# Control flow around the MoE overflow tiles: seven conditional blocks in a row rearranged as a nest

A Trainium2 kernel in Tile, reviewed for correctness before it was run.

## The reference

~~~python
import math
import jax, jax.numpy as jnp
from jax import lax
import numpy as np
D_MODEL = 1024
BATCH = 1
SEQ = 512
DEPTH = 2
F32 = jnp.float32
NEG = -1e30
LN_EPS = 1e-5
RMS_EPS = 1e-6
DN_ALPHA = (2.0 * DEPTH) ** 0.25
DN_BETA = (8.0 * DEPTH) ** -0.25
A_HEADS = 4
A_DK = 128
A_DV = 128
A_CHUNK = 64
A_KW = A_HEADS * A_DK
A_VW = A_HEADS * A_DV
B_WIDTH = 512
B_GROUP = 16
B_GROUPS = B_WIDTH // B_GROUP
B_STATE = 64
DT_MIN = 1e-3
DT_MAX = 1e-1
HEAD_DIM = 64
C_HEADS = 8
C_KV = 2
WINDOW = 128
D_HEADS = 8
D_KV = 2
MOBA_BLOCK = 256
MOBA_TOPK = 3
MOBA_QCHUNK = 64
C_QW = C_HEADS * HEAD_DIM
C_KVW = C_KV * HEAD_DIM
D_QW = D_HEADS * HEAD_DIM
D_KVW = D_KV * HEAD_DIM
EV_IN = 2 * A_KW + 2 * A_VW + B_WIDTH
EV_MIX = A_VW + B_WIDTH
OD_IN = C_QW + 2 * C_KVW + D_QW + 2 * D_KVW
OD_MIX = C_QW + D_QW
N_GROUPS = 4
EXP_PER_GROUP = 4
N_EXPERTS = N_GROUPS * EXP_PER_GROUP
EXP_HIDDEN = 256
EXP_TOPK = 2
kernel_name = 'hybrid_hgrn2_s5_swa_moba_hmoe'
def split_cols(p, widths):
    outs, start = [], 0
    for w in widths:
        outs.append(p[..., start:start + w])
        start += w
    return outs
def layer_norm(x, g, b):
    xf = x.astype(F32)
    mu = jnp.mean(xf, axis=-1, keepdims=True)
    var = jnp.mean(jnp.square(xf - mu), axis=-1, keepdims=True)
    return ((xf - mu) * lax.rsqrt(var + LN_EPS) * g.astype(F32) + b.astype(F32)).astype(x.dtype)
def hgrn2_mixer(q, f_logit, inp, gate, lower_bound, norm_g):
    Bsz, L, _ = q.shape
    n = L // A_CHUNK
    def heads(t, d):
        return t.astype(F32).reshape(Bsz, n, A_CHUNK, A_HEADS, d).transpose(0, 3, 1, 2, 4)
    lb = lower_bound.astype(F32)
    f = lb + (1.0 - lb) * jax.nn.sigmoid(f_logit.astype(F32))
    qh = heads(jax.nn.silu(q.astype(F32)), A_DK)
    kh = heads(1.0 - f, A_DK)
    lf = heads(jnp.log(f), A_DK)
    vh = heads(inp, A_DV)
    b = jnp.cumsum(lf, axis=3)
    b_last = b[:, :, :, -1:, :]
    q_dec = qh * jnp.exp(b)
    k_inv = kh * jnp.exp(-b)
    k_tail = kh * jnp.exp(b_last - b)
    causal = jnp.tril(jnp.ones((A_CHUNK, A_CHUNK), dtype=bool))
    att = jnp.where(causal, jnp.einsum('bhnck,bhnsk->bhncs', q_dec, k_inv), 0.0)
    o_intra = jnp.einsum('bhncs,bhnsv->bhncv', att, vh)
    d_state = jnp.einsum('bhnsk,bhnsv->bhnkv', k_tail, vh)
    chunk_decay = jnp.exp(b_last[:, :, :, 0, :])
    def step(S, xs):
        dec, ds = xs
        return dec[..., None] * S + ds, S
    S0 = jnp.zeros((Bsz, A_HEADS, A_DK, A_DV), F32)
    _, S_prev = lax.scan(step, S0, (jnp.moveaxis(chunk_decay, 2, 0), jnp.moveaxis(d_state, 2, 0)))
    S_prev = jnp.moveaxis(S_prev, 0, 2)
    o = o_intra + jnp.einsum('bhnck,bhnkv->bhncv', q_dec, S_prev)
    o = o * lax.rsqrt(jnp.mean(o * o, axis=-1, keepdims=True) + RMS_EPS)
    o = o.transpose(0, 2, 3, 1, 4).reshape(Bsz, L, A_VW)
    return (o * norm_g.astype(F32) * jax.nn.silu(gate.astype(F32))).astype(q.dtype)
def s5_mixer(u, a_re, a_im, log_dt, b_re, b_im, c_re, c_im, d_skip, w_glu):
    Bsz, L, _ = u.shape
    uf = u.astype(F32)
    ug = uf.reshape(Bsz, L, B_GROUPS, B_GROUP)
    dt = jnp.exp(log_dt.astype(F32))[:, None]
    ar, ai = a_re.astype(F32), a_im.astype(F32)
    mag = jnp.exp(dt * ar)
    abar_re, abar_im = mag * jnp.cos(dt * ai), mag * jnp.sin(dt * ai)
    den = ar * ar + ai * ai
    xr, xi = abar_re - 1.0, abar_im
    fr = (xr * ar + xi * ai) / den
    fi = (xi * ar - xr * ai) / den
    br, bi = b_re.astype(F32), b_im.astype(F32)
    bbar_re = fr[..., None] * br - fi[..., None] * bi
    bbar_im = fr[..., None] * bi + fi[..., None] * br
    drive_re = jnp.einsum('blgn,gpn->blgp', ug, bbar_re)
    drive_im = jnp.einsum('blgn,gpn->blgp', ug, bbar_im)
    a_full_re = jnp.broadcast_to(abar_re, drive_re.shape)
    a_full_im = jnp.broadcast_to(abar_im, drive_re.shape)
    def combine(e1, e2):
        a1r, a1i, b1r, b1i = e1
        a2r, a2i, b2r, b2i = e2
        return (a1r * a2r - a1i * a2i, a1r * a2i + a1i * a2r,
                a2r * b1r - a2i * b1i + b2r, a2r * b1i + a2i * b1r + b2i)
    _, _, h_re, h_im = lax.associative_scan(combine, (a_full_re, a_full_im, drive_re, drive_im), axis=1)
    y = (jnp.einsum('blgp,gnp->blgn', h_re, c_re.astype(F32))
         - jnp.einsum('blgp,gnp->blgn', h_im, c_im.astype(F32)))
    y = jax.nn.gelu(y.reshape(Bsz, L, B_WIDTH) + d_skip.astype(F32) * uf)
    z = jnp.einsum('blc,cf->blf', y, w_glu.astype(F32))
    return (z[..., :B_WIDTH] * jax.nn.sigmoid(z[..., B_WIDTH:])).astype(u.dtype)
def sliding_window_attention(q, k, v, sinks):
    Bsz, L, _ = q.shape
    nb = L // WINDOW
    G = C_HEADS // C_KV
    scale = HEAD_DIM ** -0.5
    qb = q.astype(F32).reshape(Bsz, nb, WINDOW, C_KV, G, HEAD_DIM) * scale
    kb = k.astype(F32).reshape(Bsz, nb, WINDOW, C_KV, HEAD_DIM)
    vb = v.astype(F32).reshape(Bsz, nb, WINDOW, C_KV, HEAD_DIM)
    prev = lambda t: jnp.concatenate([jnp.zeros_like(t[:, :1]), t[:, :-1]], axis=1)
    kk = jnp.concatenate([prev(kb), kb], axis=2)
    vv = jnp.concatenate([prev(vb), vb], axis=2)
    s = jnp.einsum('bnqhgd,bnkhd->bnhgqk', qb, kk)
    qpos = jnp.arange(WINDOW)[:, None] + WINDOW
    kpos = jnp.arange(2 * WINDOW)[None, :]
    band = (kpos <= qpos) & (qpos - kpos < WINDOW)
    first = (jnp.arange(nb) == 0)[:, None, None] & (kpos < WINDOW)[None]
    valid = band[None] & ~first
    s = jnp.where(valid[None, :, None, None], s, NEG)
    sink = sinks.astype(F32).reshape(C_KV, G)[None, None, :, :, None, None]
    m = jnp.maximum(jnp.max(s, axis=-1, keepdims=True), sink)
    p = jnp.exp(s - m)
    denom = jnp.sum(p, axis=-1, keepdims=True) + jnp.exp(sink - m)
    o = jnp.einsum('bnhgqk,bnkhd->bnqhgd', p / denom, vv)
    return o.reshape(Bsz, L, C_QW).astype(q.dtype)
def moba_attention(q, k, v):
    Bsz, L, _ = q.shape
    Lp = -(-L // MOBA_BLOCK) * MOBA_BLOCK
    nb = Lp // MOBA_BLOCK
    G = D_HEADS // D_KV
    scale = HEAD_DIM ** -0.5
    pad = ((0, 0), (0, Lp - L), (0, 0))
    qh = (jnp.pad(q.astype(F32), pad) * scale).reshape(Bsz, Lp, D_HEADS, HEAD_DIM).transpose(0, 2, 1, 3)
    kh = jnp.pad(k.astype(F32), pad).reshape(Bsz, Lp, D_KV, HEAD_DIM).transpose(0, 2, 1, 3)
    vh = jnp.pad(v.astype(F32), pad).reshape(Bsz, Lp, D_KV, HEAD_DIM).transpose(0, 2, 1, 3)
    kblk = kh.reshape(Bsz, D_KV, nb, MOBA_BLOCK, HEAD_DIM)
    vblk = vh.reshape(Bsz, D_KV, nb, MOBA_BLOCK, HEAD_DIM)
    qblk = qh.reshape(Bsz, D_KV, G, nb, MOBA_BLOCK, HEAD_DIM)
    causal = jnp.tril(jnp.ones((MOBA_BLOCK, MOBA_BLOCK), dtype=bool))
    s_own = jnp.where(causal, jnp.einsum('bhgnqd,bhnkd->bhgnqk', qblk, kblk), NEG)
    m_own = jnp.max(s_own, axis=-1)
    p_own = jnp.exp(s_own - m_own[..., None])
    l_own = jnp.sum(p_own, axis=-1).reshape(Bsz, D_HEADS, Lp)
    acc_own = jnp.einsum('bhgnqk,bhnkd->bhgnqd', p_own, vblk).reshape(Bsz, D_HEADS, Lp, HEAD_DIM)
    m_own = m_own.reshape(Bsz, D_HEADS, Lp)
    k_mean = jnp.mean(kblk, axis=3)
    cur_blk = jnp.arange(Lp) // MOBA_BLOCK
    past = jnp.arange(nb)[None, :] < cur_blk[:, None]
    gate = jnp.einsum('bhgtd,bhnd->bhgtn', qh.reshape(Bsz, D_KV, G, Lp, HEAD_DIM), k_mean)
    gate = jnp.where(past, gate, NEG).reshape(Bsz, D_HEADS, Lp, nb)
    n_sel = min(MOBA_TOPK, nb)
    _, sel = lax.top_k(gate, n_sel)
    sel_valid = sel < cur_blk[None, None, :, None]
    nc = Lp // MOBA_QCHUNK
    def chunks(t):
        return jnp.moveaxis(t.reshape(Bsz, D_HEADS, nc, MOBA_QCHUNK, *t.shape[3:]), 2, 0)
    bi = jnp.arange(Bsz)[:, None, None, None]
    hi = (jnp.arange(D_HEADS) // G)[None, :, None, None]
    def sel_chunk(args):
        qc, ic, vc, mo, lo, ao = args
        kg = kblk[bi, hi, ic]
        vg = vblk[bi, hi, ic]
        s = jnp.where(vc[..., None, None] if vc.ndim == 3 else vc[..., None],
                      jnp.einsum('bhqd,bhqsnd->bhqsn', qc, kg), NEG)
        m = jnp.maximum(mo, jnp.max(s, axis=(-2, -1)))
        p = jnp.exp(s - m[..., None, None])
        corr = jnp.exp(mo - m)
        l = lo * corr + jnp.sum(p, axis=(-2, -1))
        acc = ao * corr[..., None] + jnp.einsum('bhqsn,bhqsnd->bhqd', p, vg)
        return acc / l[..., None]
    out = lax.map(sel_chunk, (chunks(qh), chunks(sel), chunks(sel_valid),
                              chunks(m_own), chunks(l_own), chunks(acc_own)))
    out = jnp.moveaxis(out, 0, 2).reshape(Bsz, D_HEADS, Lp, HEAD_DIM).transpose(0, 2, 1, 3)
    return out.reshape(Bsz, Lp, D_QW)[:, :L].astype(q.dtype)
def hier_moe(x, w_group, b_group, w_expert, b_expert, w_gate_up, w_down):
    Bsz, L, D = x.shape
    xt = x.reshape(Bsz * L, D)
    g_prob = jax.nn.softmax((xt @ w_group).astype(F32) + b_group.astype(F32), axis=-1)
    g_top, g_idx = lax.top_k(g_prob, 1)
    e_logits = ((xt @ w_expert).astype(F32) + b_expert.astype(F32)).reshape(-1, N_GROUPS, EXP_PER_GROUP)
    e_in = jnp.take_along_axis(e_logits, g_idx[:, :, None], axis=1)[:, 0]
    e_top, e_idx = lax.top_k(e_in, EXP_TOPK)
    w_sel = jax.nn.softmax(e_top, axis=-1) * g_top
    eid = g_idx * EXP_PER_GROUP + e_idx
    gates = jnp.einsum('tk,tke->te', w_sel, jax.nn.one_hot(eid, N_EXPERTS, dtype=F32))
    y = jnp.zeros((Bsz * L, D), F32)
    for g in range(N_GROUPS):
        sl = slice(g * EXP_PER_GROUP, (g + 1) * EXP_PER_GROUP)
        hu = jnp.einsum('td,edf->tef', xt, w_gate_up[sl])
        h = jax.nn.silu(hu[..., :EXP_HIDDEN]) * hu[..., EXP_HIDDEN:]
        h = h * gates[:, sl, None].astype(h.dtype)
        y = y + jnp.einsum('tef,efd->td', h, w_down[sl])
    return y.reshape(Bsz, L, D).astype(x.dtype)
def setup_inputs(seed: int = 0) -> dict:
    key = jax.random.key(seed)
    ks = iter(jax.random.split(key, 48))
    nrm = lambda shape, s: jax.random.normal(next(ks), shape, F32) * s
    D = D_MODEL
    NEV = (DEPTH + 1) // 2
    NOD = DEPTH // 2
    sd = D ** -0.5
    x = nrm((BATCH, SEQ, D), 1.0)
    hgrn_lb_logits = nrm((DEPTH + 1, A_KW), 0.1)
    ev_w_in = jnp.concatenate([
        nrm((NEV, D, A_KW), sd),
        nrm((NEV, D, A_KW), sd),
        nrm((NEV, D, A_VW), sd * DN_BETA),
        nrm((NEV, D, A_VW), sd),
        nrm((NEV, D, B_WIDTH), sd * DN_BETA),
    ], axis=-1)
    ev_a_norm = 1.0 + nrm((NEV, A_VW), 0.02)
    ev_s5_a_re = -0.5 * jnp.exp(nrm((NEV, B_GROUPS, B_STATE), 0.02))
    ev_s5_a_im = math.pi * jnp.arange(B_STATE, dtype=F32) + nrm((NEV, B_GROUPS, B_STATE), 0.02)
    ev_s5_log_dt = jax.random.uniform(next(ks), (NEV, B_GROUPS), F32,
                                      minval=math.log(DT_MIN), maxval=math.log(DT_MAX))
    ev_s5_b_re = nrm((NEV, B_GROUPS, B_STATE, B_GROUP), (2.0 * B_GROUP) ** -0.5)
    ev_s5_b_im = nrm((NEV, B_GROUPS, B_STATE, B_GROUP), (2.0 * B_GROUP) ** -0.5)
    ev_s5_c_re = nrm((NEV, B_GROUPS, B_GROUP, B_STATE), (2.0 * B_STATE) ** -0.5)
    ev_s5_c_im = nrm((NEV, B_GROUPS, B_GROUP, B_STATE), (2.0 * B_STATE) ** -0.5)
    ev_s5_d = nrm((NEV, B_WIDTH), 1.0)
    ev_s5_w_glu = nrm((NEV, B_WIDTH, 2 * B_WIDTH), B_WIDTH ** -0.5)
    ev_w_out = nrm((NEV, EV_MIX, D), EV_MIX ** -0.5 * DN_BETA)
    od_w_in = jnp.concatenate([
        nrm((NOD, D, C_QW), sd), nrm((NOD, D, C_KVW), sd), nrm((NOD, D, C_KVW), sd * DN_BETA),
        nrm((NOD, D, D_QW), sd), nrm((NOD, D, D_KVW), sd), nrm((NOD, D, D_KVW), sd * DN_BETA),
    ], axis=-1)
    od_sinks = nrm((NOD, C_HEADS), 1.0)
    od_w_out = nrm((NOD, OD_MIX, D), OD_MIX ** -0.5 * DN_BETA)
    ln1_g = 1.0 + nrm((DEPTH, D), 0.02)
    ln1_b = nrm((DEPTH, D), 0.02)
    moe_w_group = nrm((DEPTH, D, N_GROUPS), sd)
    moe_b_group = nrm((DEPTH, N_GROUPS), 0.01)
    moe_w_expert = nrm((DEPTH, D, N_EXPERTS), sd)
    moe_b_expert = nrm((DEPTH, N_EXPERTS), 0.01)
    moe_w_gate_up = nrm((DEPTH, N_EXPERTS, D, 2 * EXP_HIDDEN), sd * DN_BETA)
    moe_w_down = nrm((DEPTH, N_EXPERTS, EXP_HIDDEN, D), EXP_HIDDEN ** -0.5 * DN_BETA)
    ln2_g = 1.0 + nrm((DEPTH, D), 0.02)
    ln2_b = nrm((DEPTH, D), 0.02)
    return {'x': x, 'hgrn_lb_logits': hgrn_lb_logits, 'ev_w_in': ev_w_in, 'ev_a_norm': ev_a_norm,
            'ev_s5_a_re': ev_s5_a_re, 'ev_s5_a_im': ev_s5_a_im, 'ev_s5_log_dt': ev_s5_log_dt,
            'ev_s5_b_re': ev_s5_b_re, 'ev_s5_b_im': ev_s5_b_im, 'ev_s5_c_re': ev_s5_c_re,
            'ev_s5_c_im': ev_s5_c_im, 'ev_s5_d': ev_s5_d, 'ev_s5_w_glu': ev_s5_w_glu,
            'ev_w_out': ev_w_out, 'od_w_in': od_w_in, 'od_sinks': od_sinks, 'od_w_out': od_w_out,
            'ln1_g': ln1_g, 'ln1_b': ln1_b, 'moe_w_group': moe_w_group, 'moe_b_group': moe_b_group,
            'moe_w_expert': moe_w_expert, 'moe_b_expert': moe_b_expert, 'moe_w_gate_up': moe_w_gate_up,
            'moe_w_down': moe_w_down, 'ln2_g': ln2_g, 'ln2_b': ln2_b}
def reference(x, hgrn_lb_logits, ev_w_in, ev_a_norm, ev_s5_a_re, ev_s5_a_im, ev_s5_log_dt,
              ev_s5_b_re, ev_s5_b_im, ev_s5_c_re, ev_s5_c_im, ev_s5_d, ev_s5_w_glu, ev_w_out,
              od_w_in, od_sinks, od_w_out, ln1_g, ln1_b, moe_w_group, moe_b_group, moe_w_expert,
              moe_b_expert, moe_w_gate_up, moe_w_down, ln2_g, ln2_b):
    lower_bounds = jnp.cumsum(jax.nn.softmax(hgrn_lb_logits.astype(F32), axis=0), axis=0)
    for layer in range(DEPTH):
        j = layer // 2
        if layer % 2 == 0:
            proj = jnp.einsum('bld,df->blf', x, ev_w_in[j])
            q_a, f_a, i_a, g_a, u_b = split_cols(proj, [A_KW, A_KW, A_VW, A_VW, B_WIDTH])
            y_a = hgrn2_mixer(q_a, f_a, i_a, g_a, lower_bounds[layer], ev_a_norm[j])
            y_b = s5_mixer(u_b, ev_s5_a_re[j], ev_s5_a_im[j], ev_s5_log_dt[j], ev_s5_b_re[j],
                           ev_s5_b_im[j], ev_s5_c_re[j], ev_s5_c_im[j], ev_s5_d[j], ev_s5_w_glu[j])
            mix = jnp.einsum('blf,fd->bld', jnp.concatenate([y_a, y_b], axis=-1), ev_w_out[j])
        else:
            proj = jnp.einsum('bld,df->blf', x, od_w_in[j])
            q_c, k_c, v_c, q_d, k_d, v_d = split_cols(proj, [C_QW, C_KVW, C_KVW, D_QW, D_KVW, D_KVW])
            y_c = sliding_window_attention(q_c, k_c, v_c, od_sinks[j])
            y_d = moba_attention(q_d, k_d, v_d)
            mix = jnp.einsum('blf,fd->bld', jnp.concatenate([y_c, y_d], axis=-1), od_w_out[j])
        x = layer_norm(DN_ALPHA * x + mix.astype(x.dtype), ln1_g[layer], ln1_b[layer])
        ffn = hier_moe(x, moe_w_group[layer], moe_b_group[layer], moe_w_expert[layer],
                       moe_b_expert[layer], moe_w_gate_up[layer], moe_w_down[layer])
        x = layer_norm(DN_ALPHA * x + ffn, ln2_g[layer], ln2_b[layer])
    return x
_drawn_inputs = setup_inputs
def setup_inputs(seed=0):
    import zlib
    import numpy as np
    out = dict(_drawn_inputs(seed))
    spreads = {}
    factors = {'hgrn_lb_logits': 8.0,
     'ev_a_norm': 87.797,
     'ev_s5_a_re': 64.0,
     'ev_s5_a_im': 64.0,
     'ev_s5_log_dt': 64.0,
     'ev_s5_b_re': 64.0,
     'ev_s5_b_im': 64.0,
     'ev_s5_c_re': 64.0,
     'ev_s5_c_im': 64.0,
     'od_sinks': 152.086,
     'moe_b_group': 64.0,
     'moe_w_expert': 2.774,
     'moe_b_expert': 200.0,
     'ev_s5_d': 6.844,
     'ev_s5_w_glu': 6.137}
    for name, (base, spread) in spreads.items():
        noise = np.random.default_rng([zlib.crc32(name.encode()), seed]).standard_normal(out[name].shape)
        drawn = base * np.exp(spread * noise) if base else spread * noise
        out[name] = __import__('jax').numpy.asarray(drawn.astype(out[name].dtype))
    for name, factor in factors.items():
        out[name] = (out[name] * factor).astype(out[name].dtype)
    return out
~~~

## The kernel before

This version passed the check below.

Parts that the change does not touch are left out, as marked.

~~~python
from contextlib import ExitStack
from itertools import islice
import concourse.bass as bass
import concourse.tile as tile
from concourse import mybir
from concourse.masks import make_identity
F32 = mybir.dt.float32
F32R = mybir.dt.float32r
BF = mybir.dt.bfloat16
I32 = mybir.dt.int32
U8 = mybir.dt.uint8
AF = mybir.ActivationFunctionType
ALU = mybir.AluOpType
AX = mybir.AxisListType
PSUM = bass.MemoryType.PSUM
DRAM = bass.MemoryType.DRAM
MUL, ADD, SUB = ALU.mult, ALU.add, ALU.subtract
L = 512
D = 1024
KD = D // 128
NT = L // 128
ALPHA = 4.0 ** 0.25
NEXP = 16
NOV = 7
NTILE = NEXP + NOV
ORD = [4 * (i % 4) + i // 4 for i in range(NEXP)]
TURN = [ORD.index(e) for e in range(NEXP)] + list(range(NEXP, NTILE))
NUNIT = 13
AHEAD = 6
HGY = 7
PSP = ()
YB = 1, 2, 2, 5, 0
NTMP = 64
NPREP = 8
NTAB = 6
NFIRST = 4
SPT = 1
PRE = 3
NSP = 2
EARLY = 6
OUTP = False
XQ, HQ = 2, 0
QCS = 0, 1
QD0, QD1, WO0, WO1 = 3, 1.2, 44, 1.6
RINT = 12582912.0
ALL = slice(None)
# ... lines 47 to 95 left out
class Stream:
# ... lines 97 to 105 left out
    def load_upto(self, u, extra=True):
        lim = len(self.units) if self.limit is None else self.limit
        while self.nl < min(u + 1, lim):
            load, can = self.units[self.nl]
            T = self.T
            ex = extra and can and T.rx is not None and self.inx < 4
            t = T.rx.tile([128, 2048], F32, name="rx") if ex else T.unit(F32)
            self.inx += ex
            load(t)
            self.raw[self.nl] = t, ex
            self.nl += 1
    def split_upto(self, c):
# ... lines 118 to 132 left out
class Trunk:
    def __init__(self, tc, ctx, ins, out, dbg=None):
        self.tc, self.nc, self.I, self.out, self.dbg = tc, tc.nc, ins, out, dbg or {}
        pool = lambda name, **k: ctx.enter_context(tc.tile_pool(name=name, **k))
# ... lines 137 to 145 left out
    def acc(self):
        return self.ps.tile([128, 512], F32, name="acc", bufs=4)
    def sd(self):
        return self.ps.tile([128, 512], F32, name="sd", bufs=2)
    def tp(self):
        return self.ps.tile([128, 512], F32, name="tp", bufs=2)
    def unit(self, dt):
        return self.up.tile([128, 2048], dt, name="u")
# ... lines 154 to 169 left out
    def consts(self):
        nc, c = self.nc, self.cst
        self.idf = c.tile([128, 128], F32, name="idf")
        make_identity(nc, self.idf)
        self.eps_ln = c.tile([128, 1], F32, name="epsln")
        nc.vector.memset(self.eps_ln, 1e-5)
        self.eps_rms = c.tile([128, 1], F32, name="epsrms")
        nc.vector.memset(self.eps_rms, 1e-6)
        self.x1d = self.dr.tile([L, D], F32, name="x1d")
        self.x2d = self.dr.tile([L, D], F32, name="x2d")
        self.yd = self.dr.tile([L, D], F32, name="yd")
    def consts2(self):
        nc, c = self.nc, self.cst
        self.lt = c.tile([128, 128], BF, name="lt")
        self.iof = c.tile([128, 128], F32, name="iof")
        f = c.tile([128, 128], F32, name="ltf")
# ... lines 186 to 189 left out
        self.onesf = c.tile([128, 128], F32, name="onesf")
        nc.gpsimd.memset(self.onesf, 1.0)
        self.ones = c.tile([128, 128], BF, name="ones")
# ... lines 193 to 195 left out
        iop = c.tile([128, 1], F32, name="iop")
        nc.gpsimd.iota(iop, pattern=[[0, 1]], base=0, channel_multiplier=1,
                       allow_small_or_imprecise_dtypes=True)
        bid = c.tile([128, 4], F32, name="bid")
        nc.gpsimd.iota(bid, pattern=[[128, 4]], base=-8192, channel_multiplier=0,
                       allow_small_or_imprecise_dtypes=True)
        self.b128 = c.tile([128, 4], F32, name="b128")
        nc.gpsimd.tensor_scalar(self.b128, bid, 8192.0, None, op0=ADD)
        self.Q = c.tile([128, 8, 5], BF, name="Q")
        nc.gpsimd.tensor_copy(self.Q[:, :, 0], iop.to_broadcast([128, 8]))
        nc.gpsimd.tensor_copy(self.Q[:, :, 1].rearrange("p (a k) -> p a k", k=2), bid.unsqueeze(2).to_broadcast([128, 4, 2]))
        self.io16 = c.tile([128, 4, 4], F32, name="io16")
        nc.gpsimd.tensor_copy(self.io16, self.iof[:, 0:4].unsqueeze(1).to_broadcast([128, 4, 4]))
        self.rm8 = c.tile([128, 16, 8], F32, name="rm8")
        nc.gpsimd.memset(self.rm8, 1.0)
        nc.gpsimd.memset(self.rm8[:, :, 0:1], 0.0)
        self.one16 = c.tile([128, 16], F32, name="one16")
        nc.gpsimd.memset(self.one16, 1.0)
    def lnparams(self, g, b, q):
        nc = self.nc
        gt = self.mo.tile([128, D], F32, name="lng", bufs=1)
        bt = self.mo.tile([128, D], F32, name="lnb", bufs=1)
# ... lines 218 to 220 left out
    def rsqrt_steps(self, z, var, n, pool, eps=1e-5, of=1):
        V = self.nc.vector
        t = lambda nm, dt=F32: pool.tile([128, n], dt, name="rq" + nm, bufs=4)
# ... lines 224 to 242 left out
    def rsqrt(self, var, n, pool, eps=1e-5):
        z = pool.tile([128, n], F32, name="rqy", bufs=4)
# ... lines 245 to 352 left out
    def even(self, x):
        nc, tc, I = self.nc, self.tc, self.I
        with ExitStack() as es:
            pj = es.enter_context(tc.tile_pool(name="pj", bufs=1))
            e5 = es.enter_context(ExitStack())
            self.s5 = e5.enter_context(tc.tile_pool(name="s5", bufs=1))
            self.new_xT()
# ... lines 360 to 371 left out
            V = pj.tile([128, NT, 512], F32, name="V")
            U = pj.tile([128, 16, 4, 2, 16], F32, name="U")
            F = pj.tile([128, 4, 512], F32, name="F")
            Q = pj.tile([128, 4, 512], F32, name="Q")
            G = pj.tile([128, NT, 512], F32, name="G")
# ... lines 377 to 386 left out
            def values():
# ... lines 388 to 392 left out
                W = [self.chunk(c["v"] + i, 1 - i) for i in range(2)]
# ... lines 394 to 400 left out
                for i in range(2, 4):
                    W = self.chunk(c["v"] + i)
# ... lines 403 to 434 left out
            self.hg = es.enter_context(tc.tile_pool(name="hg", bufs=1))
# ... lines 436 to 440 left out
    def hgrn_bounds(self, pj):
        nc, s5 = self.nc, self.s5
        V, lg = nc.vector, self.lbl
        mx = s5.tile([128, 4], F32, name="lbm")
# ... lines 445 to 451 left out
        lb = self.lb = s5.tile([128, 4], F32, name="lb")
        V.tensor_mul(lb, lg[:, 0, :], mx)
        om = self.om = s5.tile([128, 4], F32, name="lbo")
        V.tensor_scalar(om, lb, -1.0, 1.0, op0=MUL, op1=ADD)
        self.dec = pj.tile([128, 4, 8], F32, name="dec")
    def hgrn_f(self, F, Q, pj):
        nc, V = self.nc, self.nc.vector
        A, B = [self.unit(F32).rearrange("p (h t) -> p h t", h=4) for _ in range(2)]
# ... lines 460 to 480 left out
    def hgrn_main(self, V, G):
        nc, hg, I = self.nc, self.hg, self.I
        ng = hg.tile([128, 512], F32, name="ng")
        nc.gpsimd.dma_start(ng, I["ev_a_norm"].to_broadcast([128, 512]))
        cmf = hg.tile([128, 128], F32, name="cmf")
# ... lines 486 to 489 left out
        cm = hg.tile([128, 4, 128], U8, name="cm")
        nc.gpsimd.tensor_copy(cm, cmf.unsqueeze(1).to_broadcast([128, 4, 128]))
        atm, ktz = [], []
        for i in range(2):
            a = hg.tile([128, 4, 128], F32, name=f"atm{i}")
            nc.gpsimd.memset(a, 0.0)
            atm.append(a)
            k = hg.tile([128, 2, 4, 128], F32, name=f"ktz{i}")
            nc.gpsimd.memset(k, 0.0)
            ktz.append(k)
        zb = hg.tile([1, 512], BF, name="zb")
        nc.gpsimd.memset(zb, 0.0)
        S = []
        for h in range(4):
            z = hg.tile([128, 128], F32, name=f"S{h}", bufs=3)
            nc.gpsimd.memset(z, 0.0)
            S.append(z)
        ms = self.ms = hg.tile([128, NT, 4], F32, name="ms")
# ... lines 508 to 521 left out
        for tt in range(NT):
            k, a = ktz[tt % 2], atm[tt % 2]
            prev = []
            for hh in range(2):
# ... lines 526 to 530 left out
                for c in range(2):
                    for h in (2 * hh, 2 * hh + 1):
# ... lines 533 to 536 left out
                        ns = hg.tile([128, 128], F32, name=f"S{h}", bufs=3)
# ... lines 538 to 553 left out
            sq = hg.tile([128, 512], F32, name="sq", bufs=2)
# ... lines 555 to 578 left out
    def s5_first(self):
        nc, s5, I = self.nc, self.s5, self.I
        self.a16 = []
        for nm in ("re", "im"):
            t = s5.tile([16, 2, 64], F32, name="a" + nm)
            nc.sync.dma_start(t, I["ev_s5_a_" + nm][0].rearrange("(g r) p -> r g p", g=2))
            self.a16.append(t)
        self.ld = s5.tile([16, 2], F32, name="ld")
        nc.sync.dma_start(self.ld, I["ev_s5_log_dt"][0].rearrange("(g r) -> r g", g=2))
    def s5_loads(self):
# ... lines 589 to 591 left out
        for nm in ("re", "im"):
            t = s5.tile([128, 16, 16], F32, name="b" + nm)
# ... lines 594 to 597 left out
        for nm in ("re", "im"):
            cn = s5.tile([128, 2, 2, 64], F32, name="cn" + nm)
# ... lines 600 to 602 left out
        self.lgt = s5.tile([12, 128], F32, name="lblg")
        q.dma_start(self.lgt, I["hgrn_lb_logits"].rearrange("r (h k) -> (r h) k", h=4))
        self.dsk = s5.tile([128, 512], F32, name="dsk")
        q.dma_start(self.dsk, I["ev_s5_d"].to_broadcast([128, 512]))
    def s5_clear(self):
        G, s5 = self.nc.gpsimd, self.s5
        self.EPs = [[s5.tile([128, 4, 5, 2, 16], F32, name=f"EP{j}{i}") for i in range(2)] for j in range(2)]
        self.VT = [s5.tile([128, 4, 4, 2, 16], F32, name=f"VT{i}") for i in range(2)]
        self.MM = s5.tile([128, 4, 4, 32], F32, name="MM")
        self.R4 = s5.tile([128, 4, 128], F32, name="R4")
        self.H = [s5.tile([128, 4, 128], F32, name=f"H{i}") for i in range(2)]
        self.BB = [s5.tile([128, 16, 2, 16], F32, name=f"BB{i}") for i in range(2)]
# ... lines 615 to 618 left out
    def s5_consts(self):
        G, s5 = self.nc.gpsimd, self.s5
        self.dp = s5.tile([128, 16, 2, 16], F32, name="dp")
        G.tensor_copy(self.dp.rearrange("c r g n -> c g r n"), self.dsk.rearrange("c (g r n) -> c g r n", g=2, n=16))
        self.rm = s5.tile([128, 512], F32, name="dsk")
        G.memset(self.rm, 1.0)
        G.memset(self.rm.rearrange("p (c t) -> p c t", t=64)[:, :, 0:1], 0.0)
    def s5_transposes(self):
# ... lines 627 to 629 left out
        self.lbl = s5.tile([128, 3, 4], F32, name="lbl")
        nc.scalar.copy(self.lbl, tp[:, 64:76].rearrange("p (r h) -> p r h", r=3))
        self.C = []
        for i in range(2):
# ... lines 634 to 636 left out
            c = s5.tile([128, 16, 16], F32, name=f"c{i}")
            nc.scalar.copy(c, tp[:, :256].rearrange("p (r n) -> p r n", n=16))
            self.C.append(c)
    def s5_prep(self):
        nc, s5, I = self.nc, self.s5, self.I
        V = nc.vector
        lb16 = s5.tile([16, 2, 64], F32, name="dtb")
# ... lines 644 to 647 left out
        par = s5.tile([128, 3, 16], F32, name="par")
# ... lines 649 to 651 left out
        def kept():
            n[0] += 1
            return s5.tile([128, 16], F32, name=f"p{n[0]}")
        ops = Ops(lambda: s5.tile([128, 16], F32, name="ptmp", bufs=NTMP))
# ... lines 656 to 710 left out
        self.pw = [s5.tile([128, 16, 4], F32, name=f"pw{i}") for i in range(2)]
# ... lines 712 to 732 left out
    def s5_inner(self):
# ... lines 734 to 736 left out
        tmp = s5.tile([128, 16, 16], F32, name="btmp")
        for nm, x, y, op in (("re", self.fr, self.fi, SUB), ("im", self.fi, self.fr, ADD)):
            o = s5.tile([128, 16, 16], F32, name="cn" + nm)
# ... lines 740 to 746 left out
    def s5_tables(self):
# ... lines 748 to 751 left out
        x1, x2 = [s5.tile([128, 16, 32], F32, name=n) for n in ("g1", "g2")]
# ... lines 753 to 767 left out
    def s5_powers(self, x, q, k0, n, nm):
# ... lines 769 to 772 left out
        t = [s5.tile([128, 4, 4, 16], F32, name=i)[:, :, :n] for i in ("btmp", "bre", "bim", "pt")]
# ... lines 774 to 777 left out
    def s5_inputs(self, q):
        G = self.nc.gpsimd
# ... lines 780 to 786 left out
    def s5_outputs(self, q):
        G, EP = self.nc.gpsimd, self.EPs[q % 2]
# ... lines 789 to 796 left out
    def s5_batches(self, U, tabs):
        nc, s5, I = self.nc, self.s5, self.I
        Vv = nc.vector
        big = lambda nm: s5.tile([128, 4, 128], F32, name=nm)
        Y = U.rearrange("c r j g n -> c r j (g n)")
# ... lines 802 to 870 left out
    def glu_prep(self, U):
        nc = self.nc
        Y = self.Y
# ... lines 874 to 886 left out
    def glu(self):
        nc = self.nc
        W = [self.st.get(self.c["glu"] + k, 3 - k) for k in range(4)]
        self.zh, self.zl = self.unit4(), self.unit4()
        for fb in range(4):
# ... lines 892 to 901 left out
            sg = self.hg.tile([128, 512], F32, name="sg", bufs=2)
            nc.scalar.activation(sg, z[1], AF.Sigmoid)
            zz = self.hg.tile([128, 512], F32, name="zz", bufs=2)
# ... lines 905 to 921 left out
    def wo_finish(self, layer, x):
        nc, mo, I = self.nc, self.mo, self.I
        V = nc.vector
        res, mv, sts, rs = [], [], [], []
        for tt in range(NT):
            r = mo.tile([128, D], F32, name="row", bufs=self.nrow)
# ... lines 928 to 930 left out
        wg, we = [mo.tile([128, KD, n], F32, name="wr" + str(n), bufs=1) for n in (4, 16)]
# ... lines 932 to 936 left out
        bg = mo.tile([128, 2, KD], F32, name="bg", bufs=1)
# ... lines 938 to 940 left out
        bb = mo.tile([128, 20], F32, name="bb", bufs=1)
# ... lines 942 to 945 left out
        wb = mo.tile([128, KD, 2, 20], F32, name="wb", bufs=1)
# ... lines 947 to 949 left out
        gs = mo.tile([128, 20], F32, name="gs", bufs=1)
# ... lines 951 to 957 left out
        W = [self.chunk(self.c[f"wo{layer}1"] + c, 3 - c) for c in range(4)]
        for tt in range(NT):
            sts.append(mo.tile([128, 2, 6], F32, name="bnst", bufs=4))
            mv.append(mo.tile([128, 2], F32, name="bnmv", bufs=4))
            if layer == 0:
                resid(tt, 0, self.wacc[tt])
        lg = mo.tile([128, NT, 20], F32, name="lg", bufs=1)
# ... lines 965 to 1041 left out
    def odd(self):
        nc, tc, I, c = self.nc, self.tc, self.I, self.c
        with ExitStack() as es:
            at = self.at = es.enter_context(tc.tile_pool(name="at", bufs=1))
            idb = at.tile([128, 128], BF, name="idb")
            nc.vector.tensor_copy(idb, self.idf)
            mf = at.tile([128, 256], F32, name="mf")
# ... lines 1049 to 1053 left out
            mk = at.tile([128, 256], BF, name="mk")
            nc.gpsimd.tensor_copy(mk, mf)
            sk = at.tile([128, 8], F32, name="sk")
            nc.gpsimd.dma_start(sk, I["od_sinks"].to_broadcast([128, 8]))
            self.idb, self.mk, self.sk = idb, mk, sk
            self.QS = at.tile([128, 16, 512], F32R, name="QS")
            self.KH = at.tile([128, 2, 2, 512], F32R, name="KH")
            self.KL = at.tile([128, 2, 2, 512], F32R, name="KL")
            self.VH = at.tile([128, NT, 2, 128], F32R, name="VH")
            self.VL = at.tile([128, NT, 2, 128], F32R, name="VL")
# ... lines 1064 to 1076 left out
    def attention_side(self, put):
# ... lines 1078 to 1084 left out
        W = []
# ... lines 1086 to 1109 left out
        for h in range(2):
            W = [self.chunk(c["wo10"] + 2 * h + i, 1 - i) for i in range(2)]
# ... lines 1112 to 1188 left out
    def att_scores(self, job, d):
# ... lines 1190 to 1192 left out
        W = (tt + 1 - k0) * 128
        mask = self.mk[:, 256 - W:256] if m == 0 else self.mk[:, 128:256]
        mw = mask.shape[-1]
        st = at.tile([128, 6, 2], F32, name="st", bufs=4)
        one = W <= 256
        bank = None
        S = []
# ... lines 1200 to 1225 left out
    def att_exp(self, job, d):
        nc, st, W = self.nc, d["st"], d["W"]
        P = d["P"] = self.at.tile([128, 2, 512], F32, name="P", bufs=5)
# ... lines 1229 to 1242 left out
    def att_transpose(self, job, d):
        nc, P, nk = self.nc, d["P"], d["W"] // 128
        d["pt"] = []
        for b0 in range(0, nk, 2):
# ... lines 1247 to 1251 left out
            pt = self.at.tile([128, 2, 512], F32R, name="pt", bufs=4)
# ... lines 1253 to 1268 left out
    def router(self, layer, lg, between):
        nc, mo = self.nc, self.mo
        V = nc.vector
        n = [0]
        def t(shape, dt=F32):
            n[0] += 1
            return mo.tile([128] + shape, dt, name=f"r{n[0]}", bufs=1)
        Q = self.Q
# ... lines 1277 to 1281 left out
        M, S = t([4, NT, 4]), t([4, NT])
        gm, gi, ge, eg = t([NT]), t([NT]), t([NT, 4]), t([NT, 4])
        e1, e2, ex = t([NT, 4, 4]), t([NT, 4, 4]), t([NT, 4, 4])
        V.tensor_reduce(M[:, 0], el, axis=AX.X, op=ALU.max)
        V.tensor_reduce(gm, gl, axis=AX.X, op=ALU.max)
# ... lines 1287 to 1297 left out
        V.tensor_reduce(M[:, 1], e2, axis=AX.X, op=ALU.max)
        V.tensor_tensor(ex, e2, b16(M[:, 1]), op=ALU.is_lt)
        V.scalar_tensor_tensor(ex, ex, 100.0, io16, op0=MUL, op1=ADD)
        V.tensor_reduce(M[:, 3], ex, axis=AX.X, op=ALU.min)
        V.tensor_mul(M, M, eg.unsqueeze(1).to_broadcast([128, 4, NT, 4]))
        V.reduce_sum(S, M, axis=AX.X)
# ... lines 1304 to 1326 left out
        RR = t([8 * 5 * NTILE], BF)
# ... lines 1328 to 1333 left out
        OH = t([8, 128], BF)
# ... lines 1335 to 1372 left out
        V.tensor_add(tl, z, eidq)
        yield 1
        OT, R = t([8, NTILE], BF), RR.rearrange("p (q a s) -> p q a s", q=8, a=5)
        V.tensor_tensor(OT, self.iof[:, 0:NTILE].unsqueeze(1).to_broadcast([128, 8, NTILE]),
                        tl.unsqueeze(2).to_broadcast([128, 8, NTILE]), op=ALU.is_equal)
        V.tensor_copy(Q[:, :, 2], gq)
        V.tensor_sub(rem, gq, Q[:, :, 2])
        V.tensor_copy(Q[:, :, 3], rem)
        V.tensor_sub(Q[:, :, 4], rem, Q[:, :, 3])
        V.tensor_tensor(R, OT.unsqueeze(2).to_broadcast([128, 8, 5, NTILE]),
                        Q.unsqueeze(3).to_broadcast([128, 8, 5, NTILE]), op=MUL)
        yield 1
        tab2 = self.sd()
        for q in range(8):
            nc.tensor.matmul(tab2[:, 0:5 * NTILE], OH[:, q, :], R[:, q].rearrange("p a s -> p (a s)"), start=q == 0, stop=q == 7)
        oe, oi = t([NOV, 16]), t([8])
        V.tensor_tensor(oe, io.unsqueeze(1).to_broadcast([128, NOV, 16]),
                        self.iof[:, 0:NOV].unsqueeze(2).to_broadcast([128, NOV, 16]), op=ALU.is_le)
        V.reduce_sum(oi[:, 0:NOV], oe, axis=AX.X)
        V.tensor_copy(self.oint[:, 7:8], io[:, 15:16])
        V.tensor_scalar(self.oint[:, 0:NOV], oi[:, 0:NOV], 15.0, None, op0=ALU.min)
        tb = t([4, NTILE])
        tabv = tab2[:, 0:5 * NTILE].rearrange("p (a s) -> p a s", a=5)
        V.tensor_copy(tb, tabv[:, 1:5])
        V.tensor_add(self.gate, tb[:, 1], tb[:, 2])
        V.tensor_add(self.gate, self.gate, tb[:, 3])
        V.scalar_tensor_tensor(self.toki[:, 16:NTILE], tb[:, 0, 16:NTILE], 8192.0, tabv[:, 0, 16:NTILE], op0=ADD, op1=ADD)
    def gather(self, s):
        nc = self.nc
        xg = self.xg[TURN[s] % len(self.xg)]
        nc.gpsimd.indirect_dma_start(out=xg, out_offset=None, in_=self.x1d,
                                     in_offset=bass.IndirectOffsetOnAxis(ap=self.toki[:, s:s + 1], axis=0),
                                     bounds_check=L - 1, oob_is_err=False)
    def xgT(self, s):
        xt = self.unit(F32R).rearrange("p (s k t) -> p s k t", s=2, k=8)
        xg = self.xg[TURN[s] % len(self.xg)]
        for h in range(2):
            self.hilo(self.transpose4(xg, h, True), xt[:, 0, 4 * h:4 * h + 4], xt[:, 1, 4 * h:4 * h + 4])
        return xt
    def gate_up(self, hp, xt, c, hi, lo):
        for kk in range(2):
            k = 2 * c + kk
            self.mm3(hp, xt[:, 0, k], xt[:, 1, k], hi[:, kk], lo[:, kk], k == 0, k == 7)
    def hidden(self, s, hp):
        nc, mo = self.nc, self.mo
        sl = mo.tile([128, 256], F32, name="sl")
        nc.scalar.activation(sl, hp[:, 0:256], AF.Silu)
        hh = mo.tile([128, 256], F32, name="hh")
        nc.vector.tensor_mul(hh, hp[:, 256:512], sl)
        return hh
    def hiddenT(self, hh):
        tp = self.tp()
        for j in range(2):
            self.nc.tensor.transpose(tp[:, blk(j)], hh[:, j::2], self.idf)
        ht = self.mo.tile([128, 2, 256], F32R, name="ht")
        self.hilo(tp[:, :256], ht[:, 0], ht[:, 1])
        return ht
    def scatter(self, s, ys):
        return self.scattered(s, self.nc.gpsimd.indirect_dma_start(out=self.yd, out_offset=bass.IndirectOffsetOnAxis(ap=self.toki[:, s:s + 1], axis=0),
                                                                   in_=ys, in_offset=None, bounds_check=L - 1, oob_is_err=False, compute_op=ADD))
    def down(self, s, ht, W, ys=None):
        nc, mo = self.nc, self.mo
        ys = mo.tile([128, D], F32, name="row", bufs=self.nrow) if ys is None else ys
        yp = [self.acc() for _ in range(2)]
        for k in range(2):
            hi, lo = W(k)
            for c in range(2):
                cs = blk(c, 512)
                self.mm3(yp[c], ht[:, 0, blk(k)], ht[:, 1, blk(k)], hi[:, cs], lo[:, cs], k == 0, k == 1)
        for c in range(2):
            nc.scalar.activation(ys[:, blk(c, 512)], yp[c], AF.Copy, scale=self.gate[:, s:s + 1])
        return lambda: self.scatter(s, ys)
    def after(self, inst, *before):
        for b in before:
            self.tc.add_manual_dep(inst.ins, b.ins.name, mybir.DependencyInfo(mybir.DependencyClass.Sync, mybir.DependencyReason.DATA))
    def scattered(self, s, inst):
        i = TURN[s]
        if i < NEXP:
            for j, b in enumerate(self.sc):
                if (i - j) % 4:
                    self.tc.declare_no_dep(inst.ins, b.ins, reason="rows of two groups")
            self.after(inst, *self.sc[i - 4:i - 3])
            self.sc.append(inst)
        else:
            self.after(inst, *self.sc[-4:])
    def moe(self, layer, lg, between, start, before, after, finish):
        nc, tc, mo, I = self.nc, self.tc, self.mo, self.I
        st = self.st
        c = self.c[f"moe{layer}"]
        router = self.router(layer, lg, between)
        next(router)
        next(router)
        self.sc = []
        for s in ORD[0:4]:
            self.gather(s)
        st.split_upto(c + 1)
        next(router)
        xt = self.xgT(ORD[0])
        self.wq = nc.scalar
        st.load_upto(c // 2 + 4 + EARLY, False)
        self.wq = nc.sync
        st.ahead_load = AHEAD
        st.split_upto(c + 4)
        next(router)
        def products(s, qs, xt):
            nonlocal c, hp
            if qs[0] == 0:
                hp = self.acc()
            for q in qs:
                self.gate_up(hp, xt, q, *self.chunk(c))
                c += 1
        stay = layer == 1
        if stay:
            ylast = mo.tile([128, D], F32, name="ylast", bufs=1)
            tok, t4 = [mo.tile([128, n], F32, name=f"ltok{n}", bufs=1) for n in (1, NT)]
        hp = None
        products(0, (0, 1), xt)
        xn = self.xgT(ORD[1])
        products(0, (2, 3), xt)
        self.gather(ORD[4])
        hh = self.hidden(ORD[0], hp)
        for e in range(NEXP):
            more = e + 1 < NEXP
            if e + 5 <= NEXP + 1:
                self.gather(ORD[e + 5] if e + 5 < NEXP else e + 5)
            if e:
                scatter()
            if more:
                xt = xn
                products(e + 1, (0,), xt)
            ht = self.hiddenT(hh)
            if e == 0:
                run_all(router)
            if more:
                products(e + 1, (1,), xt)
                if e + 2 < NEXP:
                    xn = self.xgT(ORD[e + 2])
                products(e + 1, (2, 3), xt)
                hh = self.hidden(ORD[e + 1], hp)
            if e == 0:
                start()
            if e == 1 and stay:
                nc.gpsimd.memset(ylast, 0.0)
                nc.gpsimd.memset(tok, -1.0)
            if e == 2:
                self.lnparams(I["ln2_g"][layer], I["ln2_b"][layer], nc.gpsimd)
            if e == 3:
                nov = nc.values_load(self.oint[0:1, 7:8], min_val=0, max_val=NOV)
                oex = [nc.values_load(self.oint[0:1, o:o + 1], engines=[mybir.EngineType.SP], min_val=0, max_val=NEXP - 1)
                       for o in range(NOV)]
            scatter = self.down(ORD[e], ht, lambda k: st.get(c + k))
            c += 2
        scatter()
        gu, dn = I["moe_w_gate_up"][layer], I["moe_w_down"][layer]
        def load(o, u):
            r = self.rx.tile([128, 2048], F32, name="rx") if u < 2 else self.unit(F32)
            ex = bass.ds(oex[o], 1)
            if u < 2:
                nc.sync.dma_start(r.rearrange("p (k f) -> p k f", k=4),
                                  gu[ex, blk(u, 512), :].rearrange("o (p k) f -> p (o k) f", k=4))
            else:
                nc.sync.dma_start(r.rearrange("p (k f) -> p k f", k=2), dn[ex].rearrange("o (p k) f -> p (o k) f", k=2))
            return r
        def part(r, i, pool=False):
            t = self.unit(F32R).rearrange("p (s f) -> p s f", s=2)
            self.hilo(r[:, blk(i % 2, 1024)], t[:, 0], t[:, 1], pool)
            return t
        first = [load(0, u) for u in range(3)]
        before()
        def overflow(o, r0, W, xt):
            s = NEXP + o
            if o and stay:
                self.scatter(s - 1, ylast)
            if o == 0:
                r0, r1, r2 = first
                W = [part(r0, i) for i in range(2)]
                xt = self.xgT(s)
            else:
                r1, r2 = load(o, 1), load(o, 2)
            if o + 1 < NOV:
                r0 = load(o + 1, 0)
            W += [part(r1, 2), part(r1, 3), part(r2, 4), part(r2, 5)]
            hp = self.acc()
            for i in range(4):
                self.gate_up(hp, xt, i, *[W[i][:, j].rearrange("p (k f) -> p k f", k=2) for j in range(2)])
            hh = self.hidden(s, hp)
            if o + 1 < NOV:
                xt = self.xgT(s + 1)
            if o + 2 < NOV:
                self.gather(s + 2)
            ht = self.hiddenT(hh)
            Wd = W[4:]
            if o + 1 < NOV:
                W = [part(r0, i) for i in range(2)]
            scatter = self.down(s, ht, lambda k: (Wd[k][:, 0], Wd[k][:, 1]), ylast if stay else None)
            if stay:
                nc.gpsimd.tensor_copy(tok, self.toki[:, s:s + 1])
            else:
                scatter()
            return r0, W, xt
        state = None, None, None
        for o in range(NOV):
            with tc.If(nov > o):
                state = overflow(o, *state)
        rows = []
        mv = mo.tile([128, NT, 2], F32, name="bnmv4", bufs=1)
        for tt in range(NT):
            r = mo.tile([128, D], F32, name="row", bufs=self.nrow)
            self.after(nc.sync.dma_start(r, self.yd[blk(tt), :]), *self.sc[-4:])
            rows.append(r)
        after()
        V = nc.vector
        g, b = self.lnp
        t = lambda nm: mo.tile([128, NT], F32, name=nm, bufs=1)
        rs, sm, ss = t("lnrs"), t("lnsm"), t("lnss")
        nm = t("lnnm")
        def stats(tt):
            s = mo.tile([128, 2, 6], F32, name="bnst", bufs=4)
            for h in range(2):
                self.ln_stats(s, rows[tt], h)
            V.bn_aggr(mv[:, tt, :], s)
            return mv[:, tt, 0:1], SUB
        def sums(tt):
            nc.scalar.activation(self.xg[tt - 2], rows[tt], AF.Identity, accum_out=sm[:, tt:tt + 1])
        def means():
            V.tensor_scalar(nm[:, 2:4], sm[:, 2:4], -1.0 / D, None, op0=MUL)
        def squares(tt):
            nc.scalar.activation(self.xg[tt - 2], rows[tt], AF.Square, bias=nm[:, tt:tt + 1], accum_out=ss[:, tt:tt + 1])
        def scale(a, z):
            s = slice(a, z)
            if a < 2:
                yield from self.rsqrt_steps(rs[:, s], mv[:, s, 1], z - a, mo)
            else:
                yield from self.rsqrt_steps(rs[:, s], ss[:, s], z - a, mo, of=D)
        def norm(tt):
            r = rows[tt]
            m, op = (mv[:, tt, 0:1], SUB) if tt < 2 else (nm[:, tt:tt + 1], ADD)
            V.scalar_tensor_tensor(r, r, m, g, op0=op, op1=MUL)
            V.scalar_tensor_tensor(r, r, rs[:, tt:tt + 1], b, op0=MUL, op1=ADD)
        if layer == 0:
            stats(0)
            run_all(scale(0, 1))
            norm(0)
            stats(1)
            finish(0, rows[0])
            sums(2)
            sums(3)
            run_all(scale(1, 2))
            means()
            norm(1)
            squares(2)
            squares(3)
            run_all(scale(2, 4))
            finish(1, rows[1])
            for tt in (2, 3):
                norm(tt)
                finish(tt, rows[tt])
        else:
            y = self.unit(F32R).rearrange("p (s f) -> p s f", s=2)
            oh = self.unit4()[:, :, 0:128]
            V.tensor_scalar(t4, self.b128, -1.0, tok, op0=MUL, op1=ADD)
            V.tensor_tensor(oh, self.iof.unsqueeze(1).to_broadcast([128, NT, 128]), t4.unsqueeze(2).to_broadcast([128, NT, 128]),
                            op=ALU.is_equal)
            for c in range(2):
                self.hilo(ylast[:, blk(c, 512)], y[:, 0, blk(c, 512)], y[:, 1, blk(c, 512)])
            S = [[f() for _ in range(2)] for f in (self.sd, self.tp, self.acc, self.acc)]
            sh = mo.tile([128, NT, 2], F32, name="lnsh", bufs=1)
            def own(tt):
                for c in range(2):
                    nc.tensor.matmul(S[tt][c], self.idf, rows[tt][:, blk(c, 512)], start=True, stop=False)
            def add(tt):
                for c in range(2):
                    for i in range(2):
                        nc.tensor.matmul(S[tt][c], oh[:, tt, :], y[:, i, blk(c, 512)], start=False, stop=i == 1)
            def first_pass(tt, c):
                V.scalar_tensor_tensor(rows[tt][:, blk(c, 512)], S[tt][c], mv[:, tt, 0:1], g[:, blk(c, 512)], op0=SUB, op1=MUL)
            def second_pass(tt):
                V.scalar_tensor_tensor(rows[tt], rows[tt], rs[:, tt:tt + 1], b, op0=MUL, op1=ADD)
                finish(tt, rows[tt])
            def bn(tt):
                s = mo.tile([128, 2, 6], F32, name="bnst", bufs=4)
                for h in range(2):
                    V.bn_stats(s[:, h, :], S[tt][h])
                V.bn_aggr(mv[:, tt, :], s)
            def passes(tt, z):
                for c in range(2):
                    first_pass(tt, c)
                    for _ in range(3):
                        next(z, None)
                second_pass(tt)
                run_all(z)
            self.fuse = True
            for tt in range(NT):
                own(tt)
                add(tt)
            for tt in (2, 3):
                for c in range(2):
                    nc.scalar.activation(rows[tt][:, blk(c, 512)], S[tt][c], AF.Identity, accum_out=sh[:, tt, c:c + 1])
            bn(0)
            run_all(scale(0, 1))
            bn(1)
            passes(0, scale(1, 2))
            for tt in (2, 3):
                x = slice(tt, tt + 1)
                V.tensor_scalar(nm[:, x], sh[:, tt, 0:1], sh[:, tt, 1:2], -1.0 / D, op0=ADD, op1=MUL)
                squares(tt)
            passes(1, iter(()))
            run_all(scale(2, 4))
            for tt in (2, 3):
                norm(tt)
                finish(tt, rows[tt])
    def run(self):
        nc, tc, I = self.nc, self.tc, self.I
        st = self.st
        self.consts()
        self.plan()
        x = I["x"][0]
        for layer in range(2):
            if layer == 0:
                st.ahead_split, st.ahead_load, st.limit = 3, 2, self.c["moe0"] // 2
                self.even(x)
            else:
                self.odd()
            with ExitStack() as em:
                self.mo = em.enter_context(tc.tile_pool(name="mo", bufs=2))
                self.rx = em.enter_context(tc.tile_pool(name="rxp", bufs=4))
                self.fuse = False
                self.xg = []
                self.nrow = 6 - layer
                for i in range(4):
                    self.xg.append(self.mo.tile([128, D], F32, name=f"xg{i}", bufs=1))
                st.ahead_load = 4
                st.limit = self.end0 if layer == 0 else None
                lg = self.wo_finish(layer, x if layer == 0 else self.x2d)
                if layer == 0:
                    self.moe(layer, *lg, self.odd_load, self.odd_start, self.odd_token)
                else:
                    self.moe(layer, *lg, lambda: None, lambda: None, lambda tt, r: nc.sync.dma_start(self.out[0, blk(tt), :], r))
            self.rx = None
def trunk_kernel(tc, ins, out, dbg=None):
    with ExitStack() as ctx:
        ctx.enter_context(tc.manual_schedule())
        Trunk(tc, ctx, ins, out, dbg).run()
_INS = ['x', 'hgrn_lb_logits', 'ev_w_in', 'ev_a_norm', 'ev_s5_a_re', 'ev_s5_a_im', 'ev_s5_log_dt',
        'ev_s5_b_re', 'ev_s5_b_im', 'ev_s5_c_re', 'ev_s5_c_im', 'ev_s5_d', 'ev_s5_w_glu', 'ev_w_out',
        'od_w_in', 'od_sinks', 'od_w_out', 'ln1_g', 'ln1_b', 'moe_w_group', 'moe_b_group', 'moe_w_expert',
        'moe_b_expert', 'moe_w_gate_up', 'moe_w_down', 'ln2_g', 'ln2_b']
_OUTS = [((1, 512, 1024), 'float32')]
def kernel(**inputs):
    import numpy as _np
    import concourse.bacc as _bacc
    import concourse.tile as _tile
    from concourse import mybir as _mybir
    from concourse.bass_utils import run_bass_kernel_spmd as _run
    nc = _bacc.Bacc("TRN2", target_bir_lowering=False, num_devices=1)
    arrays, args = {}, {}
    for name in _INS:
        a = _np.ascontiguousarray(inputs[name])
        arrays[f"in_{name}_dram"] = a
        args[name] = nc.dram_tensor(f"in_{name}_dram", a.shape, _mybir.dt.from_np(a.dtype), kind="ExternalInput").ap()
    shape, dtype = _OUTS[0]
    out = nc.dram_tensor("out_0_dram", shape, _mybir.dt.from_np(_np.dtype(dtype)), kind="ExternalOutput").ap()
    with _tile.TileContext(nc) as tc:
        trunk_kernel(tc, args, out)
    r = _run(nc, [arrays], core_ids=[0])
    return r.results[0]["out_0_dram"]
~~~

## The change

After the sixteen fixed expert tiles, up to `NOV = 7` overflow tiles run, as many as the runtime count `nov` asks for. The change opens each `tc.If(nov > o)` inside the previous one through an `ExitStack`, and closes all seven together at the end. The first condition that fails then skips every later tile with one branch, where each later tile used to test the count again. The work of each overflow tile and the state handed on to the next are unchanged.

~~~diff
--- before.py
+++ after.py
@@ -1569,11 +1569,12 @@
                 nc.gpsimd.tensor_copy(tok, self.toki[:, s:s + 1])
             else:
                 scatter()
             return r0, W, xt
-        state = None, None, None
-        for o in range(NOV):
-            with tc.If(nov > o):
+        with ExitStack() as ex:
+            state = None, None, None
+            for o in range(NOV):
+                ex.enter_context(tc.If(nov > o))
                 state = overflow(o, *state)
         rows = []
         mv = mo.tile([128, NT, 2], F32, name="bnmv4", bufs=1)
         for tt in range(NT):
~~~

## The check

The check is the build for the chip, then a run in the instruction-level simulator with its race detector on. The run must end, and the outputs must be finite and agree with the reference within bounds. The ways it can end:

A. it passes
B. a data race: two accesses to the same memory (SBUF, PSUM or DRAM) that nothing orders, a PSUM bank conflict among them
C. a semaphore race: a wait that different increments can meet, or an increment or clear that is not ordered with a wait and can change what the wait sees
D. deadlock or hang: instructions wait on each other for ever, whether the build finds the cycle, the simulator stops, or the run times out
E. NaN or inf turns up in an output or on the way
F. wrong values: finite, but they differ from the reference by more than the check allows
G. a read of memory that was never written or still holds another tile's data, or an access out of bounds
H. the build refuses the kernel: no space, an operand or instruction that the hardware rules do not allow, or a check of the builder such as low-precision accumulation
I. the chip stops the program with an error

## The review, before the run

**Meaning of the branches.** `nov > o` implies `nov > o - 1`, so nesting runs exactly the bodies the row of Ifs ran, in the same order. `nov` is loaded once at `e == 3` and not rewritten. With `nov = 0` nothing runs. In layer 1 `ylast` stays 0 and `tok` stays -1, set by the memsets at `e == 1`.

**Names.** `with ExitStack() as ex` binds `ex` in `moe`. `load` has its own local `ex = bass.ds(oex[o], 1)`, and no other closure in `moe` reads `ex`. `state` still starts as three `None`s, and trip 0 takes its tiles from `first`. Safe.

**Data between levels.** `xt` and two `W` parts are written at level o and read at level o+1. Level o+1 runs only after level o, so none is read unwritten. The `r0` that is handed on has already been consumed by `W = [part(r0, i) ...]` at its own level.

**DRAM order.** Overflow scatters into `yd` keep `self.after(inst, *self.sc[-4:])` and no `declare_no_dep`, so access tracking orders them. The final `yd` reads come after the nest closes. In layer 1 `self.scatter(s - 1, ylast)` stands before the `down` that rewrites `ylast`, as before. `toki` and `gate` are not written in the nest.

**Gathers.** `gather(s + 2)` follows `xgT(s + 1)` and refills one of four fixed `xg` buffers, guarded by tracked reads. Its position is unchanged.

**PSUM.** Per level there is one `acc` for `hp` and two for `yp` out of four, with `tp` rotating over two. No PSUM tile crosses a level.

**Semaphores.** A skipped branch must leave the counts as the taken branch would. The row of Ifs already needed this, with DMAs in flight at the branch (`load(o + 1, 0)`, `gather(s + 2)`). Nesting adds inner skips whose counts must also be included in the outer skip. Tile has its own cascade-of-nested-ifs loop, so nested Ifs are a supported form. No new register is kept per level beyond `nov` and `oex`.

**Least trusted place: release of `u` slots that cross levels.** `NUNIT = 13` is presumably the number of `u` slots; the pool's own line is not shown. Levels 0 to 5 each leave three such tiles to the next level: one `xt` and two `W`. `first[2]` is a fourth kind, allocated outside and read at level 0.

- If a release takes effect after the last reader, even inside an inner If, the old pattern holds. Three come in; add the raw `r2` and four parts for 8. Then the gate/up parts are freed before the next `xt` and `W`. The peak is about 8 or 9, plus whatever `before()` prefetched.
- If a release must stand in a block enclosing all accesses, it falls after the whole inner If. In the row that meant after If o+1. In the nest it means after all deeper levels. Level 3 would then hold 1 + 9, and with `r2` and four parts would need 15 of 13. An If is scheduled as one unit, so nothing outside could free a slot, and the build would report a deadlock.

The code shown does not settle which holds. The row already used tiles allocated in one If and read in a sibling, so releases are not tied to the allocating block. `manual_schedule` also suggests program order, which favours the first reading. `rx` survives either way: two of four slots stay with `first`, and each level's `r0` and `r1` are consumed at their own level. `row`, `sl`, `hh` and `ht` are all used and released within one level.

**Numerics.** No arithmetic changes and the summation order is the same.

Chances: A 0.53, B 0.02, C 0.03, D 0.31, E 0.01, F 0.02, G 0.02, H 0.05, I 0.01.

Forecast: A

## The result

The version deadlocked.

~~~text
DeadlockException: Deadlock detected!
Tile u_4572 (needed by I-4571, BassTileConditionalBlock from kernel.py::1573) is waiting for a slot of tag 'u' (without tag= or offset=, a tile's tag is its name) of pool 'up' (bufs=13); only 3 of that tag's slots are held (by u_4563, u_4565, u_4568), but this control-flow block can't start until as many are free as its body uses.
If the tiles on a line above must be live at the same time, raise bufs= for their tag or give some of them another tag.
  line 1736, in kernel: with _tile.TileContext(nc) as tc:
~~~

## Why

**The fault.** The line `ex.enter_context(tc.If(nov > o))` leaves each If open while the next trip is traced. Seven blocks in a row become one block that holds six others. An If is placed as one unit, and the message gives the rule: "this control-flow block can't start until as many are free as its body uses". Before the change that body was one overflow tile. Now the body of an outer If also contains every deeper tile.

**Which block.** Line 1573, counted from the hunk header, is `with ExitStack() as ex:`. All seven Ifs close there, so the line does not pick one. The numbers suggest the outermost, if instructions and tiles share one counter. Between a level's last `part(r0, i)` and the next If stands a whole `down`, with two `acc` tiles, four `mm3` calls and two activations. Only the numbers 4569 and 4570 lie between u_4568 and I-4571. u_4572 comes directly after the block, so it would be the first `part(r0, 0)`.

**Code order.** The holders u_4563, u_4565 and u_4568 were made before the block, and the waiter u_4572 follows I-4571. On that reading one holder is `first[2]`, the `self.unit(F32)` in `load(0, 2)`. Its only reader is `part(r2, 4)` and `part(r2, 5)`, inside the block. The other two would come from `before()`, whose layer-0 body is left out.

**Arithmetic.** Thirteen slots less three held leaves ten, so the body's demand was at least eleven. The number itself is not printed.

- If each tile were freed at its last reader, across levels too, levels 1 to 6 would peak at eight: three that come in, the raw `r2` and four parts. Eight fits in ten, so this accounting is excluded, provided the block is the outermost one.
- If the `xt` and two `W` that level o leaves for level o+1 stay held until the inner If ends, level k peaks at 3k + 5 from k = 1 on. Level 2 needs eleven and level 6 needs 23, more than the pool has.
- If no slot is reused inside a block, the nest uses 10 + 5·8 + 5 = 55.

The printed message does not choose between the last two. Either way the demand exceeds thirteen, so emptying the pool beforehand would not help.

**Repair.** None is shown. The smallest is to restore the earlier loop, `with tc.If(nov > o):` around a single `overflow` call. That version passed the check. It cures the fault, because each If then needs slots for one tile only, and whatever crosses to the next If can be released once that If ends.

Raising `bufs=` for `u`, as the tool offers, looks hopeless (not run). A `[128, 2048]` four-byte tile takes 8 KiB per partition. With the three held, 23 becomes 26 slots, or 208 KiB. The Trainium skill's SBUF page gives about 208 KiB usable per partition in all, and other pools need room too.

The name `ex`, the indentation of `state = None, None, None` and the meaning of the conditions have nothing to do with it.

**Not settled.** The block's exact demand, the layer (0 on the reading above, since layer 1's `before` makes no tile), and whether `acc`, `tp` or `rx` would be refused next.

## On a chip

Nothing would reach a chip, because the build stops in slot allocation with `DeadlockException` and produces no program. Nothing shown says that nested branches would misbehave on the hardware; this rests on the tool message alone.

## The review in hindsight

The review found the place and the mechanism but forecast A, with 0.31 on D. It named the `u` slots that cross levels as the least trusted place. It said that a release after the inner If would make the build report a deadlock.

The wrong step is: "`manual_schedule` also suggests program order, which favours the first reading." That assumed that order inside a block decides when a cross-level slot comes back. The order of instructions alone does not tell how many slots a block must reserve before it starts.

The review's own sentence "An If is scheduled as one unit" pointed the other way. So did the branch itself. Level o+1 may be skipped, and its `xt` and `W` must be free again on that path too. The first point common to both paths lies after the inner If, which in the nest is after all deeper levels.

"The row already used tiles allocated in one If and read in a sibling" fits this as well: in the row, a common release point after the sibling exists, and the nest pushes that point to the end.

Two smaller flaws. The count started from one held slot where the tool shows three, so the overflow comes at level 2 and not level 3. "`rx` survives either way" was not tested against a block that reuses no slot, which would take twelve `rx` tiles from four.

## What to carry to other kernels

When conditional blocks are moved into one another, recount each pool for the outermost block as a whole, because the slots that must be free before it can start are reckoned over its whole body, the deeper blocks included. Follow especially the tiles written at one level and read in the next, which a row of blocks can give back between blocks. Subtract the slots already held by tiles made before the block. Equal branch conditions show that the same bodies run, not that the build can place the tiles.
